# Per-expert combine in the expert FFN with single result buffers, plus a shorter top-k and slot-table sequence

A Trainium2 kernel in raw Bass, reviewed for correctness before it was run.

## The reference

~~~python
import jax, jax.numpy as jnp
from jax import lax
import numpy as np
D_MODEL = 1024
BATCH = 1
SEQ = 512
DEPTH = 1
GRID_W = 64
N_MEM = 256
EPS = 1e-6
Q_BLOCK = 128
NA_HEADS = 8
NA_HEAD_DIM = 64
NA_WIN_R = 8
NA_WIN_C = 16
MLA_HEADS = 8
MLA_NOPE = 64
MLA_ROPE = 32
MLA_V = 64
MLA_Q_RANK = 384
MLA_KV_RANK = 256
ROPE_BASE = 10000.0
MEM_HEADS = 4
MEM_HEAD_DIM = 128
N_EXPERTS = 16
EC_FACTOR = 2
EXPERT_FF = 1024
NA_W = NA_HEADS * NA_HEAD_DIM
MLA_W = MLA_HEADS * MLA_V
MEM_W = MEM_HEADS * MEM_HEAD_DIM
N_BRANCH = 3
IN_SIZES = [NA_W, NA_W, NA_W, MLA_Q_RANK, MLA_KV_RANK, MLA_ROPE, MEM_W, N_BRANCH * D_MODEL]
IN_COLS = int(sum(IN_SIZES))
IN_SPLITS = [int(v) for v in np.cumsum(IN_SIZES)[:-1]]
kernel_name = 'hybrid_na_mla_mem_ec_block'
def rmsnorm(x, g):
    xf = x.astype(jnp.float32)
    y = xf * lax.rsqrt(jnp.mean(xf * xf, axis=-1, keepdims=True) + EPS)
    return (y * g.astype(jnp.float32)).astype(x.dtype)
def rope_1d(x, pos):
    d = x.shape[-1]
    inv = ROPE_BASE ** (-jnp.arange(0, d, 2, dtype=jnp.float32) / d)
    ang = pos.astype(jnp.float32)[:, None] * inv[None, :]
    cos = jnp.cos(ang)[None, :, None, :]
    sin = jnp.sin(ang)[None, :, None, :]
    xf = x.astype(jnp.float32)
    x1, x2 = xf[..., : d // 2], xf[..., d // 2:]
    return jnp.concatenate([x1 * cos - x2 * sin, x1 * sin + x2 * cos], axis=-1).astype(x.dtype)
def axial_rope(x, row, col):
    half = x.shape[-1] // 2
    return jnp.concatenate([rope_1d(x[..., :half], row), rope_1d(x[..., half:], col)], axis=-1)
def neighbourhood_attention(q, k, v, rpb):
    b, s, h, dh = q.shape
    rows = s // GRID_W
    kr = min(NA_WIN_R, rows)
    kc = NA_WIN_C
    q = q.reshape(b, rows, GRID_W, h, dh)
    k = k.reshape(b, rows, GRID_W, h, dh)
    v = v.reshape(b, rows, GRID_W, h, dh)
    cols = jnp.arange(GRID_W)
    col_start = jnp.clip(cols - kc // 2, 0, GRID_W - kc)
    col_idx = col_start[:, None] + jnp.arange(kc)[None, :]
    bias_c = col_idx - cols[:, None] + (NA_WIN_C - 1)
    rpb = rpb.astype(jnp.float32)
    scale = dh ** -0.5
    def row_block(r):
        rs = jnp.clip(r - kr // 2, 0, rows - kr)
        k_band = lax.dynamic_slice_in_dim(k, rs, kr, axis=1)
        v_band = lax.dynamic_slice_in_dim(v, rs, kr, axis=1)
        k_win = k_band[:, :, col_idx]
        v_win = v_band[:, :, col_idx]
        q_row = lax.dynamic_index_in_dim(q, r, axis=1, keepdims=False)
        logits = jnp.einsum('bqhd,brqkhd->bhqrk', q_row, k_win,
                            preferred_element_type=jnp.float32) * scale
        dr = rs + jnp.arange(kr) - r + (NA_WIN_R - 1)
        bias = rpb[:, dr][:, :, bias_c]
        logits = logits + bias.transpose(0, 2, 1, 3)[None]
        p = jax.nn.softmax(logits.reshape(b, h, GRID_W, kr * kc), axis=-1)
        p = p.reshape(b, h, GRID_W, kr, kc).astype(v.dtype)
        return jnp.einsum('bhqrk,brqkhd->bqhd', p, v_win)
    out = lax.map(row_block, jnp.arange(rows))
    return out.transpose(1, 0, 2, 3, 4).reshape(b, s, h * dh)
def blocked_attention(q, k, v, scale):
    b, s, h, d = q.shape
    dv = v.shape[-1]
    nb = s // Q_BLOCK
    qb = q.reshape(b, nb, Q_BLOCK, h, d).transpose(1, 0, 2, 3, 4)
    def one(qblk):
        logits = jnp.einsum('bqhd,bkhd->bhqk', qblk, k,
                            preferred_element_type=jnp.float32) * scale
        p = jax.nn.softmax(logits, axis=-1).astype(v.dtype)
        return jnp.einsum('bhqk,bkhd->bqhd', p, v)
    out = lax.map(one, qb)
    return out.transpose(1, 0, 2, 3, 4).reshape(b, s, h * dv)
def latent_attention(c_q, c_kv, k_rope, q_norm, kv_norm, w_uq, w_ukv, row, col):
    b, s, _ = c_q.shape
    q = (rmsnorm(c_q, q_norm) @ w_uq).reshape(b, s, MLA_HEADS, MLA_NOPE + MLA_ROPE)
    q_nope, q_pe = q[..., :MLA_NOPE], q[..., MLA_NOPE:]
    q = jnp.concatenate([q_nope, axial_rope(q_pe, row, col)], axis=-1)
    kv = (rmsnorm(c_kv, kv_norm) @ w_ukv).reshape(b, s, MLA_HEADS, MLA_NOPE + MLA_V)
    k_nope, v = kv[..., :MLA_NOPE], kv[..., MLA_NOPE:]
    k_pe = axial_rope(k_rope[:, :, None, :], row, col)
    k = jnp.concatenate([k_nope, jnp.broadcast_to(k_pe, (b, s, MLA_HEADS, MLA_ROPE))], axis=-1)
    return blocked_attention(q, k, v, (MLA_NOPE + MLA_ROPE) ** -0.5)
def memory_attention(q, mem, g_mem, w_mem_kv):
    b, s, _ = q.shape
    m = mem.shape[1]
    kv = rmsnorm(mem, g_mem) @ w_mem_kv
    k = kv[..., :MEM_W].reshape(b, m, MEM_HEADS, MEM_HEAD_DIM)
    v = kv[..., MEM_W:].reshape(b, m, MEM_HEADS, MEM_HEAD_DIM)
    q = q.reshape(b, s, MEM_HEADS, MEM_HEAD_DIM)
    logits = jnp.einsum('bshd,bmhd->bhsm', q, k,
                        preferred_element_type=jnp.float32) * (MEM_HEAD_DIM ** -0.5)
    p = jax.nn.softmax(logits, axis=-1).astype(v.dtype)
    return jnp.einsum('bhsm,bmhd->bshd', p, v).reshape(b, s, MEM_W)
def expert_choice_ffn(x, w_router, b_router, w_gate, w_up, w_down):
    b, s, d = x.shape
    cap = EC_FACTOR * s // N_EXPERTS
    logits = jnp.einsum('bsd,de->bse', x, w_router,
                        preferred_element_type=jnp.float32) + b_router.astype(jnp.float32)
    aff = jax.nn.softmax(logits, axis=-1)
    g, idx = lax.top_k(aff.transpose(0, 2, 1), cap)
    xs = jax.vmap(lambda xb, ib: xb[ib])(x, idx)
    hg = jnp.einsum('becd,edf->becf', xs, w_gate)
    hu = jnp.einsum('becd,edf->becf', xs, w_up)
    y = jnp.einsum('becf,efd->becd', jax.nn.silu(hg) * hu, w_down)
    y = y * g[..., None].astype(y.dtype)
    return jax.vmap(lambda yb, ib: jnp.zeros((s, d), yb.dtype).at[ib.reshape(-1)].add(yb.reshape(-1, d)))(y, idx)
def setup_inputs(seed: int = 0) -> dict:
    key = jax.random.key(seed)
    ks = jax.random.split(key, 24)
    L = DEPTH
    nrm = lambda k, shape: jax.random.normal(k, shape, jnp.float32)
    w = lambda k, shape, fan_in: nrm(k, shape) * (fan_in ** -0.5)
    gain = lambda k, shape: 1.0 + 0.05 * nrm(k, shape)
    return {
        'x': nrm(ks[0], (BATCH, SEQ, D_MODEL)),
        'mem': nrm(ks[1], (BATCH, N_MEM, D_MODEL)),
        'g_mix': gain(ks[2], (L, D_MODEL)),
        'w_in': w(ks[3], (L, D_MODEL, IN_COLS), D_MODEL),
        'na_rpb': 0.1 * nrm(ks[4], (L, NA_HEADS, 2 * NA_WIN_R - 1, 2 * NA_WIN_C - 1)),
        'mla_q_norm': gain(ks[5], (L, MLA_Q_RANK)),
        'w_mla_uq': w(ks[6], (L, MLA_Q_RANK, MLA_HEADS * (MLA_NOPE + MLA_ROPE)), MLA_Q_RANK),
        'mla_kv_norm': gain(ks[7], (L, MLA_KV_RANK)),
        'w_mla_ukv': w(ks[8], (L, MLA_KV_RANK, MLA_HEADS * (MLA_NOPE + MLA_V)), MLA_KV_RANK),
        'g_mem': gain(ks[9], (L, D_MODEL)),
        'w_mem_kv': w(ks[10], (L, D_MODEL, 2 * MEM_W), D_MODEL),
        'w_o_na': w(ks[11], (L, NA_W, D_MODEL), NA_W),
        'w_o_mla': w(ks[12], (L, MLA_W, D_MODEL), MLA_W),
        'w_o_mem': w(ks[13], (L, MEM_W, D_MODEL), MEM_W),
        'w_out': w(ks[14], (L, D_MODEL, D_MODEL), D_MODEL),
        'g_ffn': gain(ks[15], (L, D_MODEL)),
        'w_router': w(ks[16], (L, D_MODEL, N_EXPERTS), D_MODEL),
        'b_router': 0.01 * nrm(ks[17], (L, N_EXPERTS)),
        'w_gate': w(ks[18], (L, N_EXPERTS, D_MODEL, EXPERT_FF), D_MODEL),
        'w_up': w(ks[19], (L, N_EXPERTS, D_MODEL, EXPERT_FF), D_MODEL),
        'w_down': w(ks[20], (L, N_EXPERTS, EXPERT_FF, D_MODEL), EXPERT_FF),
        'g_final': gain(ks[21], (D_MODEL,)),
    }
def reference(x, mem, g_mix, w_in, na_rpb, mla_q_norm, w_mla_uq, mla_kv_norm, w_mla_ukv,
              g_mem, w_mem_kv, w_o_na, w_o_mla, w_o_mem, w_out, g_ffn, w_router, b_router,
              w_gate, w_up, w_down, g_final):
    b, s, d = x.shape
    t = jnp.arange(s)
    row, col = t // GRID_W, t % GRID_W
    h = x
    for l in range(DEPTH):
        n = rmsnorm(h, g_mix[l])
        z = n @ w_in[l]
        q_na, k_na, v_na, c_q, c_kv, k_rope, q_mem, gate_logits = jnp.split(z, IN_SPLITS, axis=-1)
        shp = (b, s, NA_HEADS, NA_HEAD_DIM)
        y_na = neighbourhood_attention(q_na.reshape(shp), k_na.reshape(shp), v_na.reshape(shp), na_rpb[l])
        y_mla = latent_attention(c_q, c_kv, k_rope, mla_q_norm[l], mla_kv_norm[l],
                                 w_mla_uq[l], w_mla_ukv[l], row, col)
        y_mem = memory_attention(q_mem, mem, g_mem[l], w_mem_kv[l])
        gates = jax.nn.sigmoid(gate_logits.reshape(b, s, N_BRANCH, d))
        merged = (gates[:, :, 0] * (y_na @ w_o_na[l])
                  + gates[:, :, 1] * (y_mla @ w_o_mla[l])
                  + gates[:, :, 2] * (y_mem @ w_o_mem[l]))
        h = h + merged @ w_out[l]
        h = h + expert_choice_ffn(rmsnorm(h, g_ffn[l]), w_router[l], b_router[l],
                                  w_gate[l], w_up[l], w_down[l])
    return rmsnorm(h, g_final)
_drawn_inputs = setup_inputs
def setup_inputs(seed=0):
    import zlib
    import numpy as np
    out = dict(_drawn_inputs(seed))
    spreads = {}
    factors = {'g_mix': 3.988,
     'na_rpb': 4.811,
     'mla_q_norm': 8.0,
     'mla_kv_norm': 8.0,
     'g_mem': 7.014,
     'b_router': 64.0,
     'g_ffn': 8.0}
    for name, (base, spread) in spreads.items():
        noise = np.random.default_rng([zlib.crc32(name.encode()), seed]).standard_normal(out[name].shape)
        drawn = base * np.exp(spread * noise) if base else spread * noise
        out[name] = __import__('jax').numpy.asarray(drawn.astype(out[name].dtype))
    for name, factor in factors.items():
        out[name] = (out[name] * factor).astype(out[name].dtype)
    return out
~~~

## The kernel before

This version passed the check below.

Parts that the change does not touch are left out, as marked.

~~~python
from contextlib import ExitStack
import numpy as np
import concourse.bass as bass
from concourse import mybir
F32 = mybir.dt.float32
F32R = mybir.dt.float32r
U32 = mybir.dt.uint32
ACT = mybir.ActivationFunctionType
ALU = mybir.AluOpType
AX = mybir.AxisListType
P = 128
D = 1024
S = 512
GRID_W = 64
ROWS = S // GRID_W
N_MEM = 256
EPS = 1e-6
NA_HEADS, NA_DIM = 8, 64
WIN_R, WIN_C = 8, 16
MLA_HEADS, NOPE, ROPE, MLA_V = 8, 64, 32, 64
Q_RANK, KV_RANK = 384, 256
ROPE_BASE = 10000.0
MEM_HEADS, MEM_DIM = 4, 128
N_EXP, FF = 16, 1024
CAP = 2 * S // N_EXP
NA_W = NA_HEADS * NA_DIM
MEM_W = MEM_HEADS * MEM_DIM
MLA_QK = NOPE + ROPE
KB = D // P
TB = S // P
MB = N_MEM // P
PAIRS = N_EXP // 2
HALF = D // 2
C_Q, C_K, C_V = 0, NA_W, 2 * NA_W
C_CQ = 3 * NA_W
C_CKV = C_CQ + Q_RANK
C_KR = C_CKV + KV_RANK
C_QM = C_KR + ROPE
C_GATE = C_QM + MEM_W
MASKED = -1.0e30
QUARTERS = 4
LOWEST = -3.0e38
G_MIX, G_MEM, G_Q, G_KV, G_FFN = 0, KB, 2 * KB, 2 * KB + 3, 2 * KB + 5
GAIN_ROWS = 3 * KB + 5
COLS_PER_TILE = P // ROWS
RPB_R, RPB_C = 2 * WIN_R - 1, 2 * WIN_C - 1
TOEP_U = 3 * COLS_PER_TILE
RPB_PITCH, RPB_PAD = 64, 16
RPB_BUF = ROWS * NA_HEADS * ROWS * RPB_PITCH
SLOT_FIRST, SLOT_PREV, SLOT_MID, SLOT_NEXT, SLOT_LAST = range(5)
SLOTS = [(SLOT_FIRST, 0, True, False), (SLOT_PREV, -1, True, False), (SLOT_MID, 0, True, True),
# ... lines 52 to 60 left out
def plan():
    jobs, steps = [], []
    def job(src, c0, n, kb):
        jobs.append((src, c0, n, kb))
        return len(jobs) - 1
    def tile(kind, args, j=None):
        steps.append(("tile", kind, args, j, 0))
    def pieces(kind, args, j, n_k, n):
# ... lines 69 to 206 left out
UNITS, FIRST_UNIT, GROUPS = [], {}, []
# ... lines 208 to 212 left out
NORM_LAG, TURN_LAG, COPY_LAG, VALUE_LAG, OUT_LAG = 1, 2, 3, 4, 5
DRAIN = OUT_LAG
PHASES = [(0, FIRST_UNIT["mla"]), (FIRST_UNIT["mla"], len(UNITS))]
# ... lines 216 to 230 left out
def build(nc, ins, out):
# ... lines 232 to 276 left out
    with ExitStack() as ctx:
# ... lines 278 to 280 left out
        K = 1024
# ... lines 282 to 329 left out
        m_lo = at("m_lo", [P, KB, S], 96 * K, F32R)
        h_tok = at("h_tok", [P, TB, D], 0)
        hn_t = [at(f"hn_t{i}", [P, S], (192 + 2 * i) * K) for i in range(2)]
        route_w = at("route_w", [P, KB, N_EXP], 200 * K)
        junk_h = at("junk_h", [P, 256], 201 * K)
        hr_tok = at("hr_tok", [P, TB, D], 96 * K)
        logit_t = at("logit_t", [N_EXP, S], 196 * K)
        aff_t = at("aff_t", [N_EXP, S], 198 * K)
        R = 176 * K
        aff = at("aff", [P, TB, N_EXP], R)
        top_v = at("top_v", [N_EXP, P], R + 256)
        top_i = at("top_i", [N_EXP, CAP], R + 768, U32)
        top_f = at("top_f", [N_EXP, P], R + 1024)
        slot_gain = at("slot_gain", [P, N_EXP], R + 1536)
        slot_id = at("slot_id", [P, N_EXP], R + 1600)
        slot_tok = at("slot_tok", [P, PAIRS], R + 1664, U32)
        row_stat = at("row_stat", [P, 4, TB], R + 1728)
        gu_w = [[at(f"gu_w{i}{c}", [P, 4, FF], off * K) for c, off in enumerate(offs)]
                for i, offs in enumerate(((16, 112, 128, 144), (48, 64, 80, 96)))]
        down_w = [at(f"down_w{c}", [P, 4, D], off * K) for c, off in enumerate((160, 32))]
        xs_cur = at("xs_cur", [P, D], 178 * K)
        xs_t = at("xs_t", [P, KB, P], 182 * K)
        hidden_t = at("hidden_t", [P, 4, P], 186 * K)
        silu_s = at("silu_s", [P, 512], 188 * K)
        hidden = at("hidden", [P, 512], 190 * K)
        ye_hi = [at(f"ye_hi{i}", [P, HALF], (192 + 2 * i) * K, F32R) for i in range(2)]
        ye_lo = [at(f"ye_lo{i}", [P, HALF], (196 + 2 * i) * K, F32R) for i in range(2)]
        one_hot = [at(f"one_hot{i}", [P, S], (200 + 2 * i) * K, F32R) for i in range(2)]
        tok_row = at("tok_row", [P, S], 204 * K)
        tok_int = at("tok_int", [P, S], 202 * K, mybir.dt.int32)
        fin_g = at("fin_g", [P, D], 178 * K)
        junk_b = at("junk_b", [P, D], 186 * K)
        SM = 206 * K
        ident = at("ident", [P, P], SM)
        ones = at("ones", [P, P], SM + 512)
        gain_t = at("gain_t", [P, 32], SM + 1024)
        stat = at("stat", [P, 64], SM + 1152)
        soft_m = at("soft_m", [P, 4, 2], SM + 1408)
        soft_s = at("soft_s", [P, 4, 2], SM + 1440)
        soft_r = at("soft_r", [P, 4, 2], SM + 1472)
        h_part = at("h_part", [P, TB, 4], SM + 1152 + 96)
        eps_col = at("eps_col", [P, 1], SM + 1504)
        route_b = at("route_b", [P, N_EXP], SM + 1536)
        gain_rows = at("gain_rows", [GAIN_ROWS, P], 200 * K)
        bank = [ctx.enter_context(nc.psum_tensor(f"bank{i}", [P, 512], F32)) for i in range(8)]
        ACC, SC, TR = bank[0:3], bank[3:6], bank[6:8]
        rpb_rows = nc.dram_tensor("rpb_rows", (ROWS, NA_HEADS * ROWS, RPB_PITCH), F32, kind="Internal").ap()
        hn_rows = nc.dram_tensor("hn_rows", (S, D), F32, kind="Internal").ap()
        def sem(name):
            return ctx.enter_context(nc.semaphore(name))
        gains_in, rpb_zeroed, rpb_in, toep_in = (sem(x) for x in ("gains_in", "rpb_zeroed", "rpb_in", "toep_in"))
        mem_in = [sem(f"mem_in{m}") for m in range(MB)]
# ... lines 382 to 404 left out
        chunk_used = sem("chunk_used")
        gate_mm, up_mm, sig_ready, hid_ready, hid_tr, hid_t_ready, down_mm, y_hi_ready, y_ready, hot_ready, comb_ps, summed = (
            sem(x) for x in ("gate_mm", "up_mm", "sig_ready", "hid_ready", "hid_tr", "hid_t_ready", "down_mm", "y_hi_ready", "y_ready",
                             "hot_ready", "comb_ps", "summed"))
        fin_g_in, fin_sq, fin_root, fin_inv, fin_ready, out_done = (sem(x) for x in ("fin_g_in", "fin_sq", "fin_root", "fin_inv", "fin_ready", "out_done"))
# ... lines 410 to 432 left out
        def probs_out(eng, u, which):
# ... lines 434 to 450 left out
            if which == 0:
                eng.activation(dst, src, ACT.Copy).then_inc(pt_done[0], 1)
            else:
                eng.tensor_copy(dst, src).then_inc(pt_done[1], 1)
        def tok_banks(t):
            return (bank[2], bank[3]) if t % 2 == 0 else (bank[6], bank[7])
        block = ctx.enter_context(nc.Block())
        @block.sync
        def _(sp):
# ... lines 460 to 486 left out
            for j in range(4, n_jobs):
                if j == out_job + 2:
                    sp.wait_ge(acc_done, last_gate + 1)
                    sp.wait_ge(gate_used, 3 * KB)
                    for t in range(TB):
                        sp.dma_start(h_tok[:, t, :], x_dram[COLS_PER_TILE * t:COLS_PER_TILE * (t + 1)]).then_inc(resid_in, 16)
                    sp.dma_start(route_w[:], ins["w_router"][0].rearrange("(k p) e -> p k e", p=P)).then_inc(route_in, 16)
                load_job(j)
# ... lines 495 to 536 left out
            next_down(PAIRS - 1, 1)
            sp.wait_ge(xs_tr, PAIRS)
            sp.dma_start(fin_g[:], ins["g_final"].partition_broadcast(P)).then_inc(fin_g_in, 16)
            for t in range(TB):
                sp.wait_ge(fin_ready, t + 1)
                sp.dma_start(out_dram[COLS_PER_TILE * t:COLS_PER_TILE * (t + 1)], h_tok[:, t, :]).then_inc(out_done, 16)
            sp.wait_ge(out_done, 16 * TB)
        @block.gpsimd
        def _(pool):
# ... lines 546 to 579 left out
            pool.wait_ge(pool_seq, seq + 1)
            pool.tensor_copy(tok_row[:], tok_int[:]).then_inc(tok_ready, 1)
            pool.wait_ge(hr_stored, 16 * TB)
            pool.wait_ge(slots_ready, 1)
            for j in range(PAIRS):
                if j > 0:
                    pool.wait_ge(xs_tr, j)
                pool.indirect_dma_start(out=xs_cur[:], out_offset=None, in_=hn_rows[:, :],
                                        in_offset=bass.IndirectOffsetOnAxis(ap=slot_tok[:, j:j + 1], axis=0)).then_inc(xs_in, 16)
        @block.scalar
        def _(act):
            def split_hi(j, q, end):
# ... lines 592 to 595 left out
                part = quarters(j, q, end)
                act.activation(w_hi[j % 2][:, part], w_raw[j % 2][:, part], ACT.Copy).then_inc(w_hi_ready, end - q)
            def root_table(n):
                act.activation(stat[:, 61 + n:62 + n], eps_col[:], ACT.Sqrt)
            def rms(which):
# ... lines 601 to 606 left out
                act.wait_ge(sumsq_done, s0 + cnt)
                act.activation(stat[:, 8 + s0:8 + s0 + cnt], stat[:, s0:s0 + cnt], ACT.Sqrt, scale=1.0 / D, bias=eps_col[:]).then_inc(root_done, 1)
            for row, name, n in ((G_MIX, "g_mix", KB), (G_MEM, "g_mem", KB), (G_Q, "mla_q_norm", 3),
                                 (G_KV, "mla_kv_norm", 2), (G_FFN, "g_ffn", KB)):
# ... lines 611 to 617 left out
            for n, st in enumerate(steps):
# ... lines 619 to 629 left out
                if st[0] == "latent":
                    act.wait_ge(latent_ready, 5)
                    act.wait_ge(acc_done, n_phase[0])
                    for i in range(5):
                        dst, src = (cq_hi[:, i, :], c_q[:, i, :]) if i < 3 else (ckv_hi[:, i - 3, :], c_kv[:, i - 3, :])
                        act.activation(dst, src, ACT.Copy).then_inc(latent_hi, 1)
                    continue
                if st[0] in ("route", "part", "rotate_key", "norm"):
                    continue
                if st[0] == "turn_h":
                    kb = st[1]
                    act.wait_ge(hnt_ps, kb + 1)
                    if kb >= 2:
                        act.wait_ge(routed, kb - 1)
                    act.activation(hn_t[kb % 2][:], TR[kb % 2][:], ACT.Copy, scale=gain_t[:, G_FFN + kb:G_FFN + kb + 1]).then_inc(hnt_ready, 1)
                    continue
                if st[0] == "unit":
# ... lines 647 to 667 left out
                    if g is not None:
                        br = GROUPS[g][0]
                        for hp in range(2 if br == "mem" else 1):
                            a = y_acc[g] + hp
                            act.wait_ge(acc_done, a + 1)
                            act.activation(y_part(y_hi, br, GROUPS[g][1], hp)[:], ACC[bank_of[a]][:], ACT.Copy).then_inc(hi_done, 1)
                            n_hi += 1
                    continue
# ... lines 676 to 690 left out
                if kind in ("memT", "nT"):
                    kb, = args
                    act.wait_ge(gain_ready, 1)
                    if kind == "memT":
                        act.activation(memt_hi[:, kb, :], ps[:, 0:N_MEM], ACT.Copy, scale=gain_t[:, G_MEM + kb:G_MEM + kb + 1]).then_inc(hi_done, 1)
                    else:
                        act.activation(nt_hi[:, kb, :], ps[:], ACT.Copy, scale=gain_t[:, G_MIX + kb:G_MIX + kb + 1]).then_inc(hi_done, 1)
                    n_hi += 1
                elif kind == "kmem":
                    act.activation(k_mem[:, args[0], :], ps[:, 0:N_MEM], ACT.Copy).then_inc(acc_free[bank_of[a]], 1)
                elif kind == "vmem":
                    m, c = args
                    act.activation(v_mem[:, m, 256 * c:256 * c + 256], ps[:, 0:256], ACT.Copy).then_inc(acc_free[bank_of[a]], 1)
                elif kind == "qna":
                    act.activation(q_na[:, args[0], :], ps[:], ACT.Copy, scale=NA_DIM ** -0.5).then_inc(acc_free[bank_of[a]], 1)
                elif kind == "kna":
                    act.activation(k_na[:, args[0], :], ps[:], ACT.Copy).then_inc(acc_free[bank_of[a]], 1)
                elif kind == "vna":
                    t, c = args
                    act.wait_ge(table_ready, 1)
                    act.activation(v_na[:, t, 256 * c:256 * c + 256], ps[:, 0:256], ACT.Copy).then_inc(acc_free[bank_of[a]], 1)
                elif kind == "qmem":
                    act.activation(q_mem[:, args[0], :], ps[:], ACT.Copy, scale=MEM_DIM ** -0.5).then_inc(acc_free[bank_of[a]], 1)
                elif kind in ("cq", "ckv"):
                    i = args[0]
# ... lines 716 to 718 left out
                    dst = c_q if kind == "cq" else c_kv
                    act.activation(dst[:, i, :], ps[:], ACT.Copy).then_inc(acc_free[bank_of[a]], 1)
                elif kind == "ssq":
                    width = Q_RANK if args[0] == "q" else KV_RANK
                    if args[0] == "kv":
                        act.wait_ge(latent_ready, 3)
                    act.activation(rms_root[:], ps[:], ACT.Sqrt, scale=1.0 / width, bias=eps_col[:]).then_inc(acc_free[bank_of[a]], 1)
                elif kind == "kpe":
                    act.activation(k_pe[NOPE:MLA_QK, :], ps[NOPE:MLA_QK, :], ACT.Copy, scale=MLA_QK ** -0.5).then_inc(acc_free[bank_of[a]], 1)
                elif kind == "uq":
                    act.activation(q_mla[0:NOPE, args[0], :], ps[0:NOPE, :], ACT.Copy).then_inc(hi_done, 1)
                    n_hi += 1
                elif kind == "uk":
                    act.activation(k_mla[0:NOPE, args[0], :], ps[0:NOPE, :], ACT.Copy, scale=MLA_QK ** -0.5).then_inc(acc_free[bank_of[a]], 1)
                elif kind == "vmla":
                    act.activation(v_mla[:, args[0], :], ps[:], ACT.Copy).then_inc(acc_free[bank_of[a]], 1)
                elif kind == "o":
                    i = args[1]
                    if n_copy >= 4:
                        act.wait_ge(gate_used, n_copy - 3)
                    act.activation(branch_o[i][:], ps[:], ACT.Copy).then_inc(acc_free[bank_of[a]], 1)
                    n_copy += 1
                elif kind == "gate":
                    if n_gate >= 2:
                        act.wait_ge(gate_used, n_gate - 1)
                    act.activation(gate_s[n_gate % 2][:], ps[:], ACT.Sigmoid).then_inc(acc_free[bank_of[a]], 1)
                    n_gate += 1
                    if n_gate == 3 * KB:
                        root_table(1)
                    br_n, d, _ = args
                    if br_n == 2:
                        act.wait_ge(merged_lo, d)
                        act.wait_ge(gate_used, n_gate)
                        act.activation(m_hi[:, d, :], merged[:, d, :], ACT.Copy).then_inc(merged_hi, 1)
            act.wait_ge(hsum_ready, 1)
            act.activation(stat[:, 20:20 + TB], stat[:, 16:16 + TB], ACT.Sqrt, scale=1.0 / D, bias=eps_col[:]).then_inc(hroot_done, 1)
            act.wait_ge(routed, KB)
            act.activation(logit_t[:], bank[3][0:N_EXP, :], ACT.Copy).then_inc(logit_ready, 1)
            act.wait_ge(soft_in, 1)
            act.activation(aff[:], aff[:], ACT.Exp).then_inc(soft_exp, 1)
            with act.Fori(0, PAIRS) as j:
                for i in range(2):
                    e = 2 * j + i
                    act.wait_ge(gate_mm, e + 1)
                    act.activation(silu_s[:], bank[0][:], ACT.Sigmoid).then_inc(sig_ready, 1)
                    act.wait_ge(hid_tr, e + 1)
                    act.activation(hidden_t[:], bank[5][:].rearrange("p (c n) -> p c n", c=4), ACT.Copy).then_inc(hid_t_ready, 1)
                    act.wait_ge(down_mm, e + 1)
                    act.activation(ye_hi[i][:], bank[4][:], ACT.Copy, scale=slot_gain[:, bass.ds(e, 1)]).then_inc(y_hi_ready, 1)
            for t in range(TB):
                act.wait_ge(summed, 2 * TB * (PAIRS - 1) + 2 * (t + 1))
                act.activation(junk_b[:], h_tok[:, t, :], ACT.Square, accum_out=stat[:, 32 + t:33 + t]).then_inc(fin_sq, 1)
                act.wait_ge(fin_sq, t + 1)
                act.activation(stat[:, 36 + t:37 + t], stat[:, 32 + t:33 + t], ACT.Sqrt, scale=1.0 / D, bias=eps_col[:]).then_inc(fin_root, 1)
        @block.tensor
        def _(pe):
            pe.wait_ge(gains_in, 80)
            pe.wait_ge(ident_ready, 1)
            pe.transpose(TR[0][:, 0:GAIN_ROWS], gain_rows[:], ident[0:GAIN_ROWS, 0:GAIN_ROWS]).then_inc(gain_ps, 1)
            def passes(n_k, ps, lhs, rhs, k0=0, end=None):
                for k in range(k0, n_k if end is None else end):
                    (l_hi, l_lo), (r_hi, r_lo) = lhs(k), rhs(k)
                    pe.matmul(ps, l_hi, r_hi, start=(k == 0), stop=False)
                    pe.matmul(ps, l_hi, r_lo, start=False, stop=False)
                    last = pe.matmul(ps, l_lo, r_hi, start=False, stop=(k == n_k - 1))
                if end is None:
                    last.then_inc(acc_done, 1)
            def scores(u):
                br, g, qb, hp = UNITS[u]
                if u >= 3:
                    pe.wait_ge(exp_done, u - 2)
                rows = slice(P * qb, P * qb + P)
                if br == "na":
                    kts = key_tiles(qb)
                    part = slice(NA_DIM * hp, NA_DIM * hp + NA_DIM)
                    pe.matmul(SC[u % 3][:, 0:P * len(kts)], q_na[part, g, rows], k_na[part, g, P * kts[0]:P * (kts[-1] + 1)],
                              start=True, stop=True).then_inc(score_done, 1)
                elif br == "mem":
                    for h in range(2):
                        last = pe.matmul(SC[u % 3][:, 256 * h:256 * h + 256], q_mem[:, 2 * g + h, rows], k_mem[:, 2 * g + h, :],
                                         start=True, stop=True)
                    last.then_inc(score_done, 1)
                else:
                    pe.matmul(SC[u % 3][:], q_mla[:, 2 * g + hp, rows], k_mla[:, 2 * g + hp, :],
                              start=True, stop=True).then_inc(score_done, 1)
            def turn(u):
# ... lines 805 to 810 left out
            def values(u):
                br, g, qb, hp = UNITS[u]
                n = group_of(u)
                if br == "mem" and qb < TB - 1 or hp == 0:
                    return
                for which in range(2):
# ... lines 817 to 840 left out
            for n, st in enumerate(steps):
# ... lines 842 to 852 left out
                if st[0] == "route":
                    kb = st[1]
                    pe.wait_ge(route_in, 16)
                    pe.wait_ge(hnt_ready, kb + 1)
                    pe.matmul(bank[3][0:N_EXP, :], route_w[:, kb, :], hn_t[kb % 2][:], start=(kb == 0), stop=(kb == KB - 1)).then_inc(routed, 1)
                    continue
                if st[0] == "unit":
# ... lines 860 to 943 left out
            for t in range(TB):
                last = pe.transpose(bank[1][:, N_EXP * t:N_EXP * t + N_EXP], logit_t[:, P * t:P * t + P], ident[0:N_EXP, 0:N_EXP])
            last.then_inc(logit_tok, 1)
            pe.wait_ge(aff_ready, 1)
            for t in range(TB):
                last = pe.transpose(bank[2][0:N_EXP, P * t:P * t + P], aff[:, t, :], ident[:])
            last.then_inc(aff_ps, 1)
            pe.wait_ge(top_ready, 2)
            pe.transpose(bank[3][:, 0:N_EXP], top_v[:], ident[0:N_EXP, 0:N_EXP])
            pe.transpose(bank[3][:, N_EXP:2 * N_EXP], top_f[:], ident[0:N_EXP, 0:N_EXP]).then_inc(top_ps, 1)
            def turn_rows():
                for kb in range(KB):
                    last = pe.transpose(bank[6 + kb // 4][:, P * (kb % 4):P * (kb % 4) + P], xs_cur[:, P * kb:P * kb + P], ident[:])
                last.then_inc(xs_tr, 1)
            def pair(j, more):
                pe.wait_ge(xs_t_ready, j + 1)
                for i in range(2):
                    e = 2 * j + i
                    rows = slice(CAP * i, CAP * i + CAP)
                    for m in range(2):
                        for c in range(2):
                            pe.wait_ge(gu_in[i][2 * m + c], 16 * (j + 1))
                            for k in range(4):
                                for hf in range(2):
                                    last = pe.matmul(bank[m][CAP * hf:CAP * hf + CAP, :], xs_t[:, 4 * c + k, rows],
                                                     gu_w[i][2 * m + c][:, k, HALF * hf:HALF * hf + HALF],
                                                     start=(c == 0 and k == 0), stop=(c == 1 and k == 3))
                            if c == 0:
                                last.then_inc(chunk_used, 1)
                        last.then_inc((gate_mm, up_mm)[m], 1)
                    pe.wait_ge(hid_ready, e + 1)
                    for c in range(4):
                        last = pe.transpose(bank[5][:, P * c:P * c + P], hidden[:, P * c:P * c + P], ident[:])
                    last.then_inc(hid_tr, 1)
                    if i == 0 and more:
                        pe.wait_ge(xs_in, 16 * (j + 2))
                        turn_rows()
                    pe.wait_ge(hid_t_ready, e + 1)
                    for c in range(2):
                        pe.wait_ge(down_in[c], 16 * (e + 1))
                        for k in range(4):
                            for hf in range(2):
                                last = pe.matmul(bank[4][CAP * hf:CAP * hf + CAP, :], hidden_t[:, k, CAP * c:CAP * c + CAP],
                                                 down_w[c][:, k, HALF * hf:HALF * hf + HALF],
                                                 start=(c == 0 and k == 0), stop=(c == 1 and k == 3))
                        if c == 0:
                            last.then_inc(chunk_used, 1)
                    last.then_inc(down_mm, 1)
                pe.wait_ge(y_ready, 2 * (j + 1))
                for t in range(TB):
                    if t >= 2:
                        pe.wait_ge(summed, 2 * TB * j + 2 * (t - 1))
                    for hf in range(2):
                        rows = slice(CAP * hf, CAP * hf + CAP)
                        for i in range(2):
                            for part, y in enumerate((ye_hi[i], ye_lo[i])):
                                last = pe.matmul(tok_banks(t)[hf][:], one_hot[i][rows, P * t:P * t + P], y[rows, :],
                                                 start=(i == 0 and part == 0), stop=(i == 1 and part == 1))
                    last.then_inc(comb_ps, 1)
            pe.wait_ge(xs_in, 16)
            turn_rows()
            with pe.Fori(0, PAIRS - 1) as j:
                pair(j, True)
            pair(PAIRS - 1, False)
        @block.vector
        def _(dve):
            chain = [0]
            def link(ins_):
                chain[0] += 1
                ins_.then_inc(dve_seq, 1)
                dve.wait_ge(dve_seq, chain[0])
            def split_lo(j, q, end):
                dve.wait_ge(w_hi_ready, QUARTERS * j + end)
                part = quarters(j, q, end)
                dve.tensor_tensor(w_lo[j % 2][:, part], w_raw[j % 2][:, part],
                                  w_hi[j % 2][:, part].bitcast(F32), ALU.subtract).then_inc(w_lo_ready, end - q)
            def inverse(r):
                link(dve.reciprocal(r, r))
            dve.wait_ge(gain_ps, 1)
            dve.tensor_copy(gain_t[:, 0:GAIN_ROWS], TR[0][:, 0:GAIN_ROWS]).then_inc(gain_ready, 1)
            dve.wait_ge(gain_ready, 1)
            def scale_rows(which):
                tok, s0, cnt = (mem_tok, 0, MB) if which == "mem" else (x_tok, MB, TB)
                dve.wait_ge(root_done, 1 if which == "mem" else 2)
                inverse(stat[:, 8 + s0:8 + s0 + cnt])
                for t in range(cnt):
                    dve.tensor_scalar(tok[:, t, :], tok[:, t, :], stat[:, 8 + s0 + t:9 + s0 + t], None, ALU.mult).then_inc(xn_ready, 1)
            n_hi = n_gate = 0
            def minus_hi(dst, ps, hi):
                return dve.tensor_tensor(dst, ps, hi.bitcast(F32), ALU.subtract)
            def norm(which, n):
                a = acc_at["ssq", which]
                dve.wait_ge(acc_free[bank_of[a]], use_of[a] + 1)
                if n < 4:
                    cols = slice(P * n, P * n + P)
                    link(dve.reciprocal(rms_root[:, cols], rms_root[:, cols]))
                    return
                c, g0 = (c_q, G_Q) if which == "q" else (c_kv, G_KV)
# ... lines 1042 to 1044 left out
            def rotate(dst, src, cos, sin):
                swap = [16 * (q // 16) + (q % 16 + 8) % 16 for q in range(32)]
                rows = slice(NOPE, MLA_QK)
                link(dve.stream_shuffle(rope_b[rows, :], src, swap))
                link(dve.tensor_tensor(rope_b[rows, :], rope_b[rows, :], sin, ALU.mult))
                link(dve.tensor_tensor(rope_a[rows, :], src, cos, ALU.mult))
                return dve.tensor_tensor(dst, rope_a[rows, :], rope_b[rows, :], ALU.add)
            for n, st in enumerate(steps):
                if st[0] in ("route", "turn_h", "part", "rope_load"):
# ... lines 1054 to 1076 left out
                if st[0] == "unit":
# ... lines 1078 to 1081 left out
                    if u is not None:
# ... lines 1083 to 1085 left out
                        if br == "na":
# ... lines 1087 to 1091 left out
                            link(dve.tensor_tensor(probs[u % 3][:, 0:w].rearrange("p (a b) -> p a b", a=ns),
                                                   SC[u % 3][:, 0:w].rearrange("p (a b) -> p a b", a=ns), bias, ALU.add))
                            dve.tensor_reduce(m[:, 0:1], probs[u % 3][:, 0:w], AX.X, ALU.max, negate=True).then_inc(max_done, 1)
                        elif br == "mem":
                            dve.tensor_reduce(m, SC[u % 3][:].rearrange("p (a b) -> p a b", a=2), AX.X, ALU.max, negate=True).then_inc(max_done, 1)
                        else:
                            dve.tensor_reduce(m[:, 0:1], SC[u % 3][:], AX.X, ALU.max, negate=True).then_inc(max_done, 1)
                    u = unit_at(st, NORM_LAG)
                    if u is not None:
# ... lines 1101 to 1136 left out
                elif kind == "gate":
# ... lines 1138 to 1142 left out
                    else:
                        link(dve.tensor_tensor(branch_o[i][:], branch_o[i][:], gate_s[n_gate % 2][:], ALU.mult))
                        dve.tensor_tensor(merged[:, d, :], merged[:, d, :], branch_o[i][:], ALU.add).then_inc(gate_used, 1)
                    n_gate += 1
                    dve.wait_ge(gate_used, n_gate)
# ... lines 1148 to 1150 left out
                elif kind == "out":
                    t, c = args
                    dve.wait_ge(acc_done, a + 1)
                    dve.wait_ge(resid_in, 16 * TB)
                    cols = slice(256 * c, 256 * c + 256)
                    dve.tensor_tensor(h_tok[:, t, cols], ps[:, 0:256], h_tok[:, t, cols], ALU.add).then_inc(acc_free[bank_of[a]], 1)
            dve.wait_ge(hsq_done, 4 * TB)
            dve.tensor_reduce(stat[:, 16:16 + TB], h_part[:], AX.X, ALU.add).then_inc(hsum_ready, 1)
            dve.wait_ge(hroot_done, 1)
            inverse(stat[:, 20:20 + TB])
            for t in range(TB):
                dve.tensor_scalar(hr_tok[:, t, :], h_tok[:, t, :], stat[:, 20 + t:21 + t], None, ALU.mult).then_inc(hr_ready, 1)
            dve.wait_ge(bias_in, 16)
            dve.wait_ge(logit_tok, 1)
            for t in range(TB):
                last = dve.scalar_tensor_tensor(aff[:, t, :], bank[1][:, N_EXP * t:N_EXP * t + N_EXP], stat[:, 20 + t:21 + t], route_b[:],
                                                ALU.mult, ALU.add)
            link(last)
            link(dve.tensor_reduce(row_stat[:, 0, :], aff[:], AX.X, ALU.max))
            dve.tensor_tensor(aff[:], aff[:], row_stat[:, 0, :].unsqueeze(2).broadcast_to([P, TB, N_EXP]), ALU.subtract).then_inc(soft_in, 1)
            dve.wait_ge(soft_exp, 1)
            link(dve.tensor_reduce(row_stat[:, 1, :], aff[:], AX.X, ALU.add))
            link(dve.reciprocal(row_stat[:, 2, :], row_stat[:, 1, :]))
            dve.tensor_tensor(aff[:], aff[:], row_stat[:, 2, :].unsqueeze(2).broadcast_to([P, TB, N_EXP]), ALU.mult).then_inc(aff_ready, 1)
            dve.wait_ge(aff_ps, 1)
            link(dve.tensor_copy(aff_t[:], bank[2][0:N_EXP, :]))
            for r in range(CAP // 8):
                v8, i8 = top_v[:, 8 * r:8 * r + 8], top_i[:, 8 * r:8 * r + 8]
                link(dve.max(v8, aff_t[:]))
                link(dve.max_index(i8, v8, aff_t[:]))
                link(dve.match_replace(aff_t[:], v8, aff_t[:], -1.0))
            for r in range(2):
                last = dve.tensor_copy(top_f[:, CAP * r:CAP * r + CAP], top_i[:])
            last.then_inc(top_ready, 1)
            dve.tensor_copy(top_v[:, CAP:2 * CAP], top_v[:, 0:CAP]).then_inc(top_ready, 1)
            dve.wait_ge(top_ps, 1)
            dve.tensor_copy(slot_gain[:], bank[3][:, 0:N_EXP])
            dve.tensor_copy(slot_id[:], bank[3][:, N_EXP:2 * N_EXP])
            for i in range(2):
                last = dve.tensor_copy(slot_tok[CAP * i:CAP * i + CAP, :], bank[3][CAP * i:CAP * i + CAP, N_EXP + i:2 * N_EXP:2])
            last.then_inc(slots_ready, 1)
            def gained_rows():
                for b in range(2):
                    g4 = gain_t[:, G_FFN + 4 * b:G_FFN + 4 * b + 4].unsqueeze(2).broadcast_to([P, 4, P])
                    last = dve.tensor_tensor(xs_t[:, 4 * b:4 * b + 4, :], bank[6 + b][:].rearrange("p (k n) -> p k n", k=4), g4, ALU.mult)
                last.then_inc(xs_t_ready, 1)
            def pair(j, more):
                for i in range(2):
                    e = 2 * j + i
                    dve.wait_ge(sig_ready, e + 1)
                    dve.tensor_tensor(hidden[:], silu_s[:], bank[0][:], ALU.mult).then_inc(silu_ready, 1)
                    dve.wait_ge(silu_ready, e + 1)
                    dve.wait_ge(up_mm, e + 1)
                    dve.tensor_tensor(hidden[:], hidden[:], bank[1][:], ALU.mult).then_inc(hid_ready, 1)
                    dve.tensor_scalar(one_hot[i][:], tok_row[:], slot_id[:, bass.ds(e, 1)], None, ALU.is_equal).then_inc(hot_ready, 1)
                    if i == 1 and more:
                        dve.wait_ge(xs_tr, j + 2)
                        gained_rows()
                    dve.wait_ge(y_hi_ready, e + 1)
                    dve.scalar_tensor_tensor(ye_lo[i][:], bank[4][:], slot_gain[:, bass.ds(e, 1)], ye_hi[i][:].bitcast(F32),
                                             ALU.mult, ALU.subtract).then_inc(y_ready, 1)
                for t in range(TB):
                    dve.wait_ge(comb_ps, TB * j + (t + 1))
                    for hf in range(2):
                        cols = slice(HALF * hf, HALF * hf + HALF)
                        dve.tensor_tensor(h_tok[:, t, cols], tok_banks(t)[hf][:], h_tok[:, t, cols], ALU.add).then_inc(summed, 1)
            dve.wait_ge(tok_ready, 1)
            dve.wait_ge(xs_tr, 1)
            gained_rows()
            with dve.Fori(0, PAIRS - 1) as j:
                pair(j, True)
            pair(PAIRS - 1, False)
            dve.wait_ge(fin_g_in, 16)
            for t in range(TB):
                dve.wait_ge(fin_root, t + 1)
                link(dve.reciprocal(stat[:, 40 + t:41 + t], stat[:, 36 + t:37 + t]))
                dve.scalar_tensor_tensor(h_tok[:, t, :], h_tok[:, t, :], stat[:, 40 + t:41 + t], fin_g[:], ALU.mult, ALU.mult).then_inc(fin_ready, 1)
INPUTS = ["x", "mem", "g_mix", "w_in", "na_rpb", "mla_q_norm", "w_mla_uq", "mla_kv_norm", "w_mla_ukv", "g_mem",
          "w_mem_kv", "w_o_na", "w_o_mla", "w_o_mem", "w_out", "g_ffn", "w_router", "b_router", "w_gate", "w_up",
          "w_down", "g_final"]
def shape_constants():
    t = np.arange(S)
    col, row = t // ROWS, t % ROWS
    d = ROPE // 2
    inv = (ROPE_BASE ** (-np.arange(0, d, 2, dtype=np.float32) / d)).astype(np.float32)
    cos, sin = np.zeros((ROPE, S), np.float32), np.zeros((ROPE, S), np.float32)
    for part, pos in enumerate((row, col)):
        ang = (pos.astype(np.float32)[None, :] * inv[:, None]).astype(np.float32)
        r0 = d * part
        cos[r0:r0 + d // 2] = cos[r0 + d // 2:r0 + d] = np.cos(ang)
        sin[r0:r0 + d // 2] = -np.sin(ang)
        sin[r0 + d // 2:r0 + d] = np.sin(ang)
    return {"rope_cos": cos, "rope_sin": sin}
def kernel(**inputs):
# ... lines 1245 to 1250 left out
    for name, a in given.items():
        arrays[f"in_{name}"] = a
        aps[name] = nc.dram_tensor(f"in_{name}", a.shape, mybir.dt.from_np(a.dtype), kind="ExternalInput").ap()
    out = nc.dram_tensor("out", (1, S, D), F32, kind="ExternalOutput").ap()
# ... lines 1255 to 1257 left out
~~~

## The change

The change adds each expert's output back to the tokens as soon as that expert's down projection is done, instead of once per pair. `ye_hi`, `ye_lo` and `one_hot` therefore shrink to one buffer each, and the PE and VectorE semaphore counts move from pairs to experts. The top-k reads its first round straight from PSUM and skips the last `match_replace`. `slot_tok` is published before `slot_gain` and `slot_id` so that the gather can start earlier, and the Sqrt table is loaded ahead of the final norm.

~~~diff
--- before.py
+++ after.py
@@ -351,11 +351,11 @@
         xs_t = at("xs_t", [P, KB, P], 182 * K)
         hidden_t = at("hidden_t", [P, 4, P], 186 * K)
         silu_s = at("silu_s", [P, 512], 188 * K)
         hidden = at("hidden", [P, 512], 190 * K)
-        ye_hi = [at(f"ye_hi{i}", [P, HALF], (192 + 2 * i) * K, F32R) for i in range(2)]
-        ye_lo = [at(f"ye_lo{i}", [P, HALF], (196 + 2 * i) * K, F32R) for i in range(2)]
-        one_hot = [at(f"one_hot{i}", [P, S], (200 + 2 * i) * K, F32R) for i in range(2)]
+        ye_hi = at("ye_hi", [P, HALF], 192 * K, F32R)
+        ye_lo = at("ye_lo", [P, HALF], 194 * K, F32R)
+        one_hot = at("one_hot", [P, S], 196 * K, F32R)
         tok_row = at("tok_row", [P, S], 204 * K)
         tok_int = at("tok_int", [P, S], 202 * K, mybir.dt.int32)
         fin_g = at("fin_g", [P, D], 178 * K)
         junk_b = at("junk_b", [P, D], 186 * K)
@@ -763,11 +763,12 @@
                     act.activation(silu_s[:], bank[0][:], ACT.Sigmoid).then_inc(sig_ready, 1)
                     act.wait_ge(hid_tr, e + 1)
                     act.activation(hidden_t[:], bank[5][:].rearrange("p (c n) -> p c n", c=4), ACT.Copy).then_inc(hid_t_ready, 1)
                     act.wait_ge(down_mm, e + 1)
-                    act.activation(ye_hi[i][:], bank[4][:], ACT.Copy, scale=slot_gain[:, bass.ds(e, 1)]).then_inc(y_hi_ready, 1)
+                    act.activation(ye_hi[:], bank[4][:], ACT.Copy, scale=slot_gain[:, bass.ds(e, 1)]).then_inc(y_hi_ready, 1)
+            root_table(2)
             for t in range(TB):
-                act.wait_ge(summed, 2 * TB * (PAIRS - 1) + 2 * (t + 1))
+                act.wait_ge(summed, 2 * TB * (N_EXP - 1) + 2 * (t + 1))
                 act.activation(junk_b[:], h_tok[:, t, :], ACT.Square, accum_out=stat[:, 32 + t:33 + t]).then_inc(fin_sq, 1)
                 act.wait_ge(fin_sq, t + 1)
                 act.activation(stat[:, 36 + t:37 + t], stat[:, 32 + t:33 + t], ACT.Sqrt, scale=1.0 / D, bias=eps_col[:]).then_inc(fin_root, 1)
         @block.tensor
@@ -988,19 +989,18 @@
                                                  start=(c == 0 and k == 0), stop=(c == 1 and k == 3))
                         if c == 0:
                             last.then_inc(chunk_used, 1)
                     last.then_inc(down_mm, 1)
-                pe.wait_ge(y_ready, 2 * (j + 1))
-                for t in range(TB):
-                    if t >= 2:
-                        pe.wait_ge(summed, 2 * TB * j + 2 * (t - 1))
-                    for hf in range(2):
-                        rows = slice(CAP * hf, CAP * hf + CAP)
-                        for i in range(2):
-                            for part, y in enumerate((ye_hi[i], ye_lo[i])):
-                                last = pe.matmul(tok_banks(t)[hf][:], one_hot[i][rows, P * t:P * t + P], y[rows, :],
-                                                 start=(i == 0 and part == 0), stop=(i == 1 and part == 1))
-                    last.then_inc(comb_ps, 1)
+                    pe.wait_ge(y_ready, e + 1)
+                    for t in range(TB):
+                        if t >= 2:
+                            pe.wait_ge(summed, 2 * TB * e + 2 * (t - 1))
+                        for hf in range(2):
+                            rows = slice(CAP * hf, CAP * hf + CAP)
+                            for part, y in enumerate((ye_hi, ye_lo)):
+                                last = pe.matmul(tok_banks(t)[hf][:], one_hot[rows, P * t:P * t + P], y[rows, :],
+                                                 start=(part == 0), stop=(part == 1))
+                        last.then_inc(comb_ps, 1)
             pe.wait_ge(xs_in, 16)
             turn_rows()
             with pe.Fori(0, PAIRS - 1) as j:
                 pair(j, True)
@@ -1172,24 +1172,25 @@
             link(dve.tensor_reduce(row_stat[:, 1, :], aff[:], AX.X, ALU.add))
             link(dve.reciprocal(row_stat[:, 2, :], row_stat[:, 1, :]))
             dve.tensor_tensor(aff[:], aff[:], row_stat[:, 2, :].unsqueeze(2).broadcast_to([P, TB, N_EXP]), ALU.mult).then_inc(aff_ready, 1)
             dve.wait_ge(aff_ps, 1)
-            link(dve.tensor_copy(aff_t[:], bank[2][0:N_EXP, :]))
             for r in range(CAP // 8):
                 v8, i8 = top_v[:, 8 * r:8 * r + 8], top_i[:, 8 * r:8 * r + 8]
-                link(dve.max(v8, aff_t[:]))
-                link(dve.max_index(i8, v8, aff_t[:]))
-                link(dve.match_replace(aff_t[:], v8, aff_t[:], -1.0))
+                left = bank[2][0:N_EXP, :] if r == 0 else aff_t[:]
+                link(dve.max(v8, left))
+                link(dve.max_index(i8, v8, left))
+                if r < CAP // 8 - 1:
+                    link(dve.match_replace(aff_t[:], v8, left, -1.0))
             for r in range(2):
                 last = dve.tensor_copy(top_f[:, CAP * r:CAP * r + CAP], top_i[:])
             last.then_inc(top_ready, 1)
             dve.tensor_copy(top_v[:, CAP:2 * CAP], top_v[:, 0:CAP]).then_inc(top_ready, 1)
             dve.wait_ge(top_ps, 1)
-            dve.tensor_copy(slot_gain[:], bank[3][:, 0:N_EXP])
-            dve.tensor_copy(slot_id[:], bank[3][:, N_EXP:2 * N_EXP])
             for i in range(2):
                 last = dve.tensor_copy(slot_tok[CAP * i:CAP * i + CAP, :], bank[3][CAP * i:CAP * i + CAP, N_EXP + i:2 * N_EXP:2])
             last.then_inc(slots_ready, 1)
+            dve.tensor_copy(slot_gain[:], bank[3][:, 0:N_EXP])
+            link(dve.tensor_copy(slot_id[:], bank[3][:, N_EXP:2 * N_EXP]))
             def gained_rows():
                 for b in range(2):
                     g4 = gain_t[:, G_FFN + 4 * b:G_FFN + 4 * b + 4].unsqueeze(2).broadcast_to([P, 4, P])
                     last = dve.tensor_tensor(xs_t[:, 4 * b:4 * b + 4, :], bank[6 + b][:].rearrange("p (k n) -> p k n", k=4), g4, ALU.mult)
@@ -1201,20 +1202,20 @@
                     dve.tensor_tensor(hidden[:], silu_s[:], bank[0][:], ALU.mult).then_inc(silu_ready, 1)
                     dve.wait_ge(silu_ready, e + 1)
                     dve.wait_ge(up_mm, e + 1)
                     dve.tensor_tensor(hidden[:], hidden[:], bank[1][:], ALU.mult).then_inc(hid_ready, 1)
-                    dve.tensor_scalar(one_hot[i][:], tok_row[:], slot_id[:, bass.ds(e, 1)], None, ALU.is_equal).then_inc(hot_ready, 1)
+                    dve.tensor_scalar(one_hot[:], tok_row[:], slot_id[:, bass.ds(e, 1)], None, ALU.is_equal).then_inc(hot_ready, 1)
                     if i == 1 and more:
                         dve.wait_ge(xs_tr, j + 2)
                         gained_rows()
                     dve.wait_ge(y_hi_ready, e + 1)
-                    dve.scalar_tensor_tensor(ye_lo[i][:], bank[4][:], slot_gain[:, bass.ds(e, 1)], ye_hi[i][:].bitcast(F32),
+                    dve.scalar_tensor_tensor(ye_lo[:], bank[4][:], slot_gain[:, bass.ds(e, 1)], ye_hi[:].bitcast(F32),
                                              ALU.mult, ALU.subtract).then_inc(y_ready, 1)
-                for t in range(TB):
-                    dve.wait_ge(comb_ps, TB * j + (t + 1))
-                    for hf in range(2):
-                        cols = slice(HALF * hf, HALF * hf + HALF)
-                        dve.tensor_tensor(h_tok[:, t, cols], tok_banks(t)[hf][:], h_tok[:, t, cols], ALU.add).then_inc(summed, 1)
+                    for t in range(TB):
+                        dve.wait_ge(comb_ps, TB * e + (t + 1))
+                        for hf in range(2):
+                            cols = slice(HALF * hf, HALF * hf + HALF)
+                            dve.tensor_tensor(h_tok[:, t, cols], tok_banks(t)[hf][:], h_tok[:, t, cols], ALU.add).then_inc(summed, 1)
             dve.wait_ge(tok_ready, 1)
             dve.wait_ge(xs_tr, 1)
             gained_rows()
             with dve.Fori(0, PAIRS - 1) as j:
~~~

## The check

The check is the build for the chip, then a run in the instruction-level simulator with its race detector on. The run must end, and the outputs must be finite and agree with the reference within bounds. The ways it can end:

A. it passes
B. a data race: two accesses to the same memory (SBUF, PSUM or DRAM) that nothing orders, a PSUM bank conflict among them
C. a semaphore race: a wait that different increments can meet, or an increment or clear that is not ordered with a wait and can change what the wait sees
D. deadlock or hang: instructions wait on each other for ever, whether the build finds the cycle, the simulator stops, or the run times out
E. NaN or inf turns up in an output or on the way
F. wrong values: finite, but they differ from the reference by more than the check allows
G. a read of memory that was never written or still holds another tile's data, or an access out of bounds
H. the build refuses the kernel: no space, an operand or instruction that the hardware rules do not allow, or a check of the builder such as low-precision accumulation
I. the chip stops the program with an error

## The review, before the run

**Banks 6 and 7 (least trusted).** Two users share them. `turn_rows` writes the next pair's transposed rows to `bank[6 + kb // 4]`. `tok_banks(t)` gives `(bank[6], bank[7])` for odd t.

PE order inside `pair(j, True)` at i = 0:
- It transposes `hidden`, then runs `if i == 0 and more: ... turn_rows()`, so banks 6/7 hold the rows for pair j+1.
- It runs the down matmuls and then `pe.wait_ge(y_ready, e + 1)`.
- The combine now runs here. t = 1 and t = 3 write banks 6/7 with `start=(part == 0)`, which overwrites them. The Trainium skill's page "PSUM — Partial Sum Buffer" says such a first matmul overwrites its output.

The only reader of the transposes is `gained_rows`. VectorE calls it under `if i == 1 and more`, after it has summed all four tiles of i = 0. At that point banks 6/7 hold the t = 3 combine of expert 2j, not the gathered rows. In the old code the combine followed both experts, and its y_ready wait placed it after `gained_rows`.

`gained_rows` cannot simply be earlier, because `xs_t` still feeds expert 2j+1's gate and up matmuls. So `xs_t` is correct only for pair 0, which is filled before the loop. Pairs 1 to 7 all receive wrong inputs.

**Is it a race?** No. The t = 3 write precedes `gained_rows` through `dve.wait_ge(comb_ps, TB * e + (t + 1))`. The next write to banks 6/7 follows it through y_ready. Every access is ordered; the data is wrong.

**Size of the error.**
- The stale bank holds gained expert output, and `gained_rows` multiplies it by `g_ffn`, which is about 8.
- For pair 0, inputs are about 8, so hg and hu are about 8. Their product is about 45, and y is about 30 after the slot gain.
- About 16 of the 128 tokens of t = 3 belong to the expert, so about 1/8 of the contraction is nonzero. The next hg is about 8·30·0.35, or 85, and y is about 4e3.
- `hidden` is a product of two projections, so y is roughly squared per pair: 4e3, 6e7, 1e16, 1e33. In pair 5 hg·hu exceeds the fp32 maximum.
- Infinities of both signs then meet in the down matmul and become NaN in `h_tok`. The final `ACT.Square` overflows for any row above about 2e19 in any case.
- With only 4 selected tokens instead of 16, overflow still comes by about pair 5.

**Single buffers: safe.**
- `ye_hi` for e+1 is written after down_mm e+2, and PE issues that after combine e.
- `one_hot` and `ye_lo` are rewritten after VectorE has waited for all four comb_ps of e.
- `one_hot` is ready before PE reads it, because y_ready comes later in VectorE order, as before.

**Counts: safe.** summed rises by 8 per expert. PE's waits are 8e+2 and 8e+4, and ACT's last wait is 120+8 = 128 = 16·8. comb_ps rises by 4 per expert and is waited at 4e+t+1. y_ready rises by 1 and is waited at e+1. No wait cycle: combine e needs only VectorE work of e, and VectorE's xs_tr j+2 was already incremented at i = 0.

**Banks 2, 3, 4: safe.** The t = 0 combine of e+1 waits on y_ready, which follows the sums of e. Bank 4 is rewritten only after y_ready.

**Address reuse: safe.** `one_hot` at 196K covers `logit_t`, whose PE reads precede logit_tok. `ye_hi` and `ye_lo` cover `hn_t`, finished long before.

**Top-k: safe.** Round 0 reads `bank[2]`, the only PSUM input. `match_replace` writes all of `aff_t` before round 1 reads it. Dropping the last replace loses nothing.

**Slot tables: safe.** `slot_gain` and `slot_id` now come after slots_ready, but `link` holds VectorE, and ACT reaches `slot_gain` through xs_t_ready and gate_mm.

**`root_table(2)`: safe.** It writes `stat` column 63, inside the 64 columns.

Chances: A 2, B 4, C 1, D 2, E 66, F 21, G 1, H 2, I 1.

Forecast: E

## The result

The version produced NaN or inf.

~~~text
NonfiniteError: bank5 has 32771 nonfinite elements, 50.00457763671875%
~~~

## The repair

A later version passed the same check. Against the failing version:

~~~diff
--- before.py
+++ after.py
@@ -970,19 +970,19 @@
                                                      gu_w[i][2 * m + c][:, k, HALF * hf:HALF * hf + HALF],
                                                      start=(c == 0 and k == 0), stop=(c == 1 and k == 3))
                             if c == 0:
                                 last.then_inc(chunk_used, 1)
                         last.then_inc((gate_mm, up_mm)[m], 1)
                     pe.wait_ge(hid_ready, e + 1)
                     for c in range(4):
                         last = pe.transpose(bank[5][:, P * c:P * c + P], hidden[:, P * c:P * c + P], ident[:])
                     last.then_inc(hid_tr, 1)
-                    if i == 0 and more:
+                    if i == 1 and more:
                         pe.wait_ge(xs_in, 16 * (j + 2))
                         turn_rows()
                     pe.wait_ge(hid_t_ready, e + 1)
                     for c in range(2):
                         pe.wait_ge(down_in[c], 16 * (e + 1))
                         for k in range(4):
                             for hf in range(2):
                                 last = pe.matmul(bank[4][CAP * hf:CAP * hf + CAP, :], hidden_t[:, k, CAP * c:CAP * c + CAP],
                                                  down_w[c][:, k, HALF * hf:HALF * hf + HALF],
~~~

## Why

**The fault.** Banks 6 and 7 have two users, and the change let one overwrite the other's unread data. `turn_rows` writes the gathered rows of the next pair there: `pe.transpose(bank[6 + kb // 4]...`. `tok_banks(t)` returns `(bank[6], bank[7])` for odd t, so the combine also writes there.

**Order of events in `pair(j, True)`.**

1. At i = 0, PE meets `if i == 0 and more:` and calls `turn_rows()`. Banks 6 and 7 now hold the rows for pair j+1.
2. Still at i = 0, PE does the down matmuls, waits `pe.wait_ge(y_ready, e + 1)` and runs the combine, which the change moved inside the expert loop. Tiles t = 1 and t = 3 overwrite both banks, because `start=(part == 0)` makes the first matmul overwrite.
3. VectorE sums the four tiles of i = 0. Only at i = 1, under `if i == 1 and more:`, does it call `gained_rows`. The banks then hold the t = 3 combine of expert 2j.

In the earlier version the combine came after both experts. Its wait `pe.wait_ge(y_ready, 2 * (j + 1))` was met only after `gained_rows`, so the same place for `turn_rows` was safe.

All these accesses are ordered by semaphores or by engine order, so no race is reported. From pair 1 on, `xs_t` holds expert output times the `g_ffn` gain instead of gathered rows. Each wrong pair feeds the next, and `hidden` is a product of two projections, so magnitudes are roughly squared per pair until fp32 overflows.

**The message.** bank5 has 128 × 512 = 65536 elements, and 32771 of them is 50.0046%. It holds the transpose of `hidden`. The count fits finite but huge gate values. Where the gate value is strongly negative, its sigmoid underflows and `hidden` is about 0. Where it is positive, the product with `bank[1]` overflows. About half of the elements would then be nonfinite. This reading is inferred. The message does not say which pair it was, nor whether the values were inf or NaN. No message names bank0 or bank1, which agrees with finite projections.

**The repair.** The single changed line is `if i == 1 and more:` around `turn_rows()`. It removes the cause.

- At i = 1, PE has already run the combine of i = 0. The wait `pe.wait_ge(hid_ready, e + 1)` also shows that VectorE has finished the sums of i = 0, since VectorE produces this `hidden` after them. Banks 6 and 7 are free.
- VectorE then waits `dve.wait_ge(xs_tr, j + 2)`, runs `gained_rows`, and only afterwards raises y_ready for this expert. The next combine waits for that, so it cannot overwrite the rows.
- The gate and up matmuls of the pair's second expert are already done, so overwriting `xs_t` is safe.

The repair leaves the rest of the change untouched: the single `ye_hi`, `ye_lo` and `one_hot`, the new counts, the top-k read from PSUM, the reordered slot tables and `root_table(2)`. The repaired version passed with all of them, so none of them failed the check. What the later transposes cost in time is not shown.

## On a chip

Yes: the program itself overwrites the rows before they are read, so a chip would compute the same wrong expert inputs. The Trainium skill's page "PSUM — Partial Sum Buffer" says that the first matmul of a group overwrites its output, and that mistakes in the use of shared PSUM banks can give wrong numbers without an error. How the chip's numbers would end is not run.

## The review in hindsight

The review was right in both cause and letter. The deciding step was to list both users of banks 6 and 7 and to place the reader in VectorE order: "At that point banks 6/7 hold the t = 3 combine of expert 2j, not the gathered rows." It then separated this from a race by showing that every access is ordered. Its growth estimate, roughly squaring per pair, turned the forecast from finite wrong values to overflow.

One detail it left out is where the failure would surface first. It wrote that infinities "meet in the down matmul and become NaN in `h_tok`", but the checker stopped earlier, at bank5. The code places the transposes of `hidden` into `bank[5]` before the down matmuls. The review's own estimate that hg·hu overflows first already pointed to `hidden`, whose transposes fill that bank. Its pair number remains an estimate, because the message names no trip.

## What to carry to other kernels

When a block of work moves from after a loop into its body, list every buffer and PSUM bank that it writes, and look for data parked there in an earlier trip for a reader in a later one. Semaphores can order every access and still leave the reader with the wrong contents, so check which write is the last before each read. If outputs feed the next trip's inputs through products, estimate the growth: stale data can overflow to inf before any output is compared.
